# A change to a kernel

A Trainium2 kernel in Tile for eight cores. Each change is traced through the code before it is run; then its result is given, and at the end why.

## The reference

~~~python
import math
import jax, jax.numpy as jnp
from jax import lax
import numpy as np
D_MODEL = 1024
BATCH = 1
SEQ = 256
DEPTH = 2
N_EVEN = (DEPTH + 1) // 2
N_ODD = DEPTH // 2
D_FF = 2816
N_MOD = 9
EPS = 1e-6
ATT_HEADS = 4
ATT_QK_DIM = 64
ATT_V_DIM = 2 * ATT_QK_DIM
QK_COLS = ATT_HEADS * 2 * ATT_QK_DIM
ATT_WIDTH = ATT_HEADS * ATT_V_DIM
Q_BLOCK = 128
POOL_WINDOWS = (2, 4, 8, 16)
POOL_GROUPS = len(POOL_WINDOWS)
POOL_WIDTH = D_MODEL // 2
POOL_GROUP_DIM = POOL_WIDTH // POOL_GROUPS
AB_IN_WIDTH = 2 * QK_COLS + ATT_WIDTH + POOL_WIDTH
MIX_WIDTH = ATT_WIDTH + POOL_WIDTH
CONV_WIDTH = D_MODEL
CONV_K = 3
kernel_name = "hybrid_diffattn_pool_shortconv_macaron_adaln"
def rmsnorm(x, g):
    xf = x.astype(jnp.float32)
    y = xf * lax.rsqrt(jnp.mean(xf * xf, axis=-1, keepdims=True) + EPS)
    return (y * g.astype(jnp.float32)).astype(x.dtype)
def modulated_norm(x, g, shift, scale):
    return rmsnorm(x, g) * (1 + scale) + shift
def swiglu(h, wg, wu, wd):
    return (jax.nn.silu(h @ wg) * (h @ wu)) @ wd
def diff_attention(q1, q2, k1, k2, v, lam):
    b, h, s, _ = q1.shape
    nb = s // Q_BLOCK
    scale = ATT_QK_DIM ** -0.5
    kpos = jnp.arange(s)
    def blocks(q):
        return q.reshape(b, h, nb, Q_BLOCK, q.shape[-1]).transpose(2, 0, 1, 3, 4)
    def one_block(args):
        qa, qb, i = args
        qpos = i * Q_BLOCK + jnp.arange(Q_BLOCK)
        mask = kpos[None, :] <= qpos[:, None]
        def probs(q, k):
            sc = jnp.einsum('bhqd,bhkd->bhqk', q, k).astype(jnp.float32) * scale
            sc = jnp.where(mask, sc, -jnp.inf)
            return jax.nn.softmax(sc, axis=-1)
        w = probs(qa, k1) - lam * probs(qb, k2)
        return jnp.einsum('bhqk,bhkd->bhqd', w.astype(v.dtype), v)
    out = lax.map(one_block, (blocks(q1), blocks(q2), jnp.arange(nb)))
    return out.transpose(1, 2, 0, 3, 4).reshape(b, h, s, v.shape[-1])
def multiscale_pool(u, pool_w, pool_scale):
    b, s, _ = u.shape
    uf = u.astype(jnp.float32).reshape(b, s, POOL_GROUPS, POOL_GROUP_DIM)
    cs = jnp.cumsum(uf, axis=1)
    t = jnp.arange(s)
    outs = []
    for g, w in enumerate(POOL_WINDOWS):
        csg = cs[:, :, g]
        lagged = jnp.pad(csg, ((0, 0), (w, 0), (0, 0)))[:, :s]
        cnt = jnp.minimum(t + 1, w).astype(jnp.float32)[None, :, None]
        outs.append((csg - lagged) / cnt - uf[:, :, g])
    d = jnp.stack(outs, axis=2)
    y = jnp.einsum('bsgc,gcd->bsgd', d, pool_w.astype(jnp.float32))
    y = y.reshape(b, s, POOL_WIDTH) * pool_scale.astype(jnp.float32)
    return y.astype(u.dtype)
def attn_pool_mixer(h, layer_idx, w_in, qk_g, lq1, lk1, lq2, lk2, subln_g, pool_w, pool_scale, w_out):
    b, s, _ = h.shape
    proj = h @ w_in
    q, k, v, u = jnp.split(proj, [QK_COLS, 2 * QK_COLS, 2 * QK_COLS + ATT_WIDTH], axis=-1)
    q = rmsnorm(q.reshape(b, s, ATT_HEADS, 2, ATT_QK_DIM), qk_g[0]).transpose(0, 2, 3, 1, 4)
    k = rmsnorm(k.reshape(b, s, ATT_HEADS, 2, ATT_QK_DIM), qk_g[1]).transpose(0, 2, 3, 1, 4)
    v = v.reshape(b, s, ATT_HEADS, ATT_V_DIM).transpose(0, 2, 1, 3)
    lam_init = 0.8 - 0.6 * math.exp(-0.3 * layer_idx)
    f32 = jnp.float32
    lam = (jnp.exp(jnp.sum(lq1.astype(f32) * lk1.astype(f32)))
           - jnp.exp(jnp.sum(lq2.astype(f32) * lk2.astype(f32))) + lam_init)
    o = diff_attention(q[:, :, 0], q[:, :, 1], k[:, :, 0], k[:, :, 1], v, lam)
    o = rmsnorm(o, subln_g) * (1 - lam_init)
    o = o.transpose(0, 2, 1, 3).reshape(b, s, ATT_WIDTH)
    p = multiscale_pool(u, pool_w, pool_scale)
    return jnp.concatenate([o, p], axis=-1) @ w_out
def short_conv_mixer(h, w_in, conv_w, w_out):
    b_gate, c_gate, xin = jnp.split(h @ w_in, 3, axis=-1)
    v = c_gate * xin
    s = v.shape[1]
    vp = jnp.pad(v, ((0, 0), (CONV_K - 1, 0), (0, 0)))
    y = conv_w[0] * vp[:, 0:s]
    for j in range(1, CONV_K):
        y = y + conv_w[j] * vp[:, j:j + s]
    return (b_gate * y) @ w_out
def setup_float32(seed: int = 0) -> dict:
    key = jax.random.key(0)
    ks = jax.random.split(key, 24)
    f32 = jnp.float32
    def nrm(k, shape, scale):
        return jax.random.normal(k, shape, f32) * scale
    D = D_MODEL
    return {
        "x": nrm(ks[0], (BATCH, SEQ, D), 1.0),
        "c": nrm(ks[1], (BATCH, D), 1.0),
        "norm_g": 1.0 + nrm(ks[2], (DEPTH, 3, D), 0.05),
        "w_ada": nrm(ks[3], (DEPTH, D, N_MOD * D), D ** -0.5),
        "b_ada": nrm(ks[4], (DEPTH, N_MOD * D), 0.02),
        "ffn_wg": nrm(ks[5], (DEPTH, 2, D, D_FF), D ** -0.5),
        "ffn_wu": nrm(ks[6], (DEPTH, 2, D, D_FF), D ** -0.5),
        "ffn_wd": nrm(ks[7], (DEPTH, 2, D_FF, D), D_FF ** -0.5),
        "w_in_ab": nrm(ks[8], (N_EVEN, D, AB_IN_WIDTH), D ** -0.5),
        "qk_norm_g": 1.0 + nrm(ks[9], (N_EVEN, 2, ATT_QK_DIM), 0.05),
        "lambda_q1": nrm(ks[10], (N_EVEN, ATT_QK_DIM), 0.1),
        "lambda_k1": nrm(ks[11], (N_EVEN, ATT_QK_DIM), 0.1),
        "lambda_q2": nrm(ks[12], (N_EVEN, ATT_QK_DIM), 0.1),
        "lambda_k2": nrm(ks[13], (N_EVEN, ATT_QK_DIM), 0.1),
        "subln_g": 1.0 + nrm(ks[14], (N_EVEN, ATT_V_DIM), 0.05),
        "pool_w": nrm(ks[15], (N_EVEN, POOL_GROUPS, POOL_GROUP_DIM, POOL_GROUP_DIM), POOL_GROUP_DIM ** -0.5),
        "pool_scale": 1.0 + nrm(ks[16], (N_EVEN, POOL_WIDTH), 0.1),
        "w_out_ab": nrm(ks[17], (N_EVEN, MIX_WIDTH, D), MIX_WIDTH ** -0.5),
        "w_in_c": nrm(ks[18], (N_ODD, D, 3 * CONV_WIDTH), D ** -0.5),
        "conv_w": nrm(ks[19], (N_ODD, CONV_K, CONV_WIDTH), CONV_K ** -0.5),
        "w_out_c": nrm(ks[20], (N_ODD, CONV_WIDTH, D), CONV_WIDTH ** -0.5),
    }
def reference_float32(x, c, norm_g, w_ada, b_ada, ffn_wg, ffn_wu, ffn_wd, w_in_ab, qk_norm_g,
              lambda_q1, lambda_k1, lambda_q2, lambda_k2, subln_g, pool_w, pool_scale,
              w_out_ab, w_in_c, conv_w, w_out_c):
    b = x.shape[0]
    c_act = jax.nn.silu(c)
    for l in range(DEPTH):
        mod = (c_act @ w_ada[l] + b_ada[l]).reshape(b, N_MOD, 1, D_MODEL)
        sh1, sc1, g1, sh2, sc2, g2, sh3, sc3, g3 = [mod[:, i] for i in range(N_MOD)]
        h = modulated_norm(x, norm_g[l, 0], sh1, sc1)
        x = x + 0.5 * g1 * swiglu(h, ffn_wg[l, 0], ffn_wu[l, 0], ffn_wd[l, 0])
        h = modulated_norm(x, norm_g[l, 1], sh2, sc2)
        if l % 2 == 0:
            e = l // 2
            m = attn_pool_mixer(h, l, w_in_ab[e], qk_norm_g[e], lambda_q1[e], lambda_k1[e],
                                lambda_q2[e], lambda_k2[e], subln_g[e], pool_w[e],
                                pool_scale[e], w_out_ab[e])
        else:
            o = l // 2
            m = short_conv_mixer(h, w_in_c[o], conv_w[o], w_out_c[o])
        x = x + g2 * m
        h = modulated_norm(x, norm_g[l, 2], sh3, sc3)
        x = x + 0.5 * g3 * swiglu(h, ffn_wg[l, 1], ffn_wu[l, 1], ffn_wd[l, 1])
    return x
_drawn_inputs = setup_float32
def setup_float32(seed=0):
    import zlib
    import numpy as np
    out = dict(_drawn_inputs(seed))
    spreads = {}
    factors = {'qk_norm_g': 4.14, 'lambda_q1': 8.0, 'lambda_q2': 3.016, 'subln_g': 2.844}
    for name, (base, spread) in spreads.items():
        noise = np.random.default_rng([zlib.crc32(name.encode()), seed]).standard_normal(out[name].shape)
        drawn = base * np.exp(spread * noise) if base else spread * noise
        out[name] = __import__('jax').numpy.asarray(drawn.astype(out[name].dtype))
    for name, factor in factors.items():
        out[name] = (out[name] * factor).astype(out[name].dtype)
    return out
def setup_inputs():
    return {k: jnp.asarray(v).astype(jnp.bfloat16) for k, v in setup_float32(0).items()}
def reference(**inputs):
    out = reference_float32(**{k: v.astype(jnp.float32) for k, v in inputs.items()})
    return jax.tree.map(lambda v: v.astype(jnp.bfloat16), out)
~~~

## The kernel

This version passes the check below. Parts that the changes do not touch are left out, as marked.

~~~python
import math
import numpy as np
import ml_dtypes
import concourse.bass as bass
from concourse import mybir
BF = mybir.dt.bfloat16
F32 = mybir.dt.float32
ALU = mybir.AluOpType
AF = mybir.ActivationFunctionType
AX = mybir.AxisListType
GROUPS = [list(range(8))]
ALL = ("core_a", "core_b", "hbm")
# ... lines 13 to 48 left out
def kernel(tc, ins, outs):
# ... lines 50 to 54 left out
    with tc.sbuf_pool(name="wt", bufs=1) as W, tc.sbuf_pool(name="sb", bufs=2) as S, \
            tc.psum_pool(name="pu", bufs=3) as PU, tc.psum_pool(name="pd", bufs=1) as PD, \
# ... lines 57 to 81 left out
        def piece(us, out, in_, i=0):
            pieces.append((us, out, in_, i))
# ... lines 84 to 122 left out
        bank, last = [0.0], [None]
        def feed(us, ev=None):
            bank[0] += us
            last[0] = ev
            while pieces and bank[0] > 0.3:
                t, out, in_, _ = pieces.pop(0)
                d = ld(out=out, in_=in_)
                if ev is not None:
                    tc.add_manual_dep(d.ins, ev.ins.name, sync_dep, reason="load pacing")
                bank[0] -= t
        def need(*tiles):
            def waiting():
                return any(p_[1].tensor is t_[:].tensor or p_[1].tensor.name == t_[:].tensor.name
                           for p_ in pieces for t_ in tiles)
            while waiting():
                feed(max(0.0, 0.31 - bank[0]), last[0])
# ... lines 139 to 159 left out
        def start_chain(n, ev=None):
            while len(chain) < n:
# ... lines 162 to 165 left out
                elif ev is not None:
                    tc.add_manual_dep(d.ins, ev.ins.name, sync_dep, reason="load pacing")
                chain.append(d)
# ... lines 169 to 198 left out
        class Exchange:
# ... lines 200 to 202 left out
            def send(self, dst, src, kind, pattern):
                r = self.cc.sems[self.i]
                self.i += 1
                inc = self.cc.remote_dma_broadcast_einops(dst, src, remote_sem=r, **{kind: pattern})
                self.cc.wait_inc(r, inc, acquire=[dst])
                if self.i == len(self.cc.sems):
                    self.cm.__exit__(None, None, None)
        ex = [None]
        def allgather(dst, src):
            ex[0].send(dst, src, "repeat", "R p f -> S p R f")
        def alltoall(dst, src):
            ex[0].send(dst, src, "rearrange", "R p S f -> S p R f")
# ... lines 215 to 217 left out
        spin = PU.tile([128, 512], F32, tag="u", name="spin")
# ... lines 219 to 228 left out
        for hb in range(2):
# ... lines 230 to 259 left out
        def mods_mm(l, i0, i1):
            n = i1 - i0
            while any(p_[1].tensor.name == wa[l][:].tensor.name and p_[3] < i1 for p_ in pieces):
                feed(max(0.0, 0.31 - bank[0]), last[0])
            ps = PM.tile([128, 8, n, 2], F32, tag="m", name="mods")
            for i in range(n):
                for m in range(8):
                    col = (i0 + i) * 1024 + m * 128
                    mm(ps[:, m, i, :], wa[l][:, col:col + 128], chl[:, 8, :], start=True, stop=True)
            return ps
        def mods_pack(ps, dst, n):
            f = S.tile([128, 8, n], F32, tag=f"msum{n}", bufs=1, name="msum")
            V.tensor_reduce(f[:], ps[:], AX.X, ALU.add)
# ... lines 273 to 279 left out
            return [v] + derive(l, i0, i1, tmp[:])
        ST = ("A", "B")
        class Half:
            pass
        nop = lambda: None
        hv = [Half(), Half()]
        for h_ in hv:
            h_.msg, h_.rn, h_.yq, h_.rqs, h_.fq = None, [], [], [], []
        def open_ex(stream, what):
            dsts = []
            for w in what.split():
                if w[0] == "m":
                    dsts.append(mrcv[:])
                    continue
                h = hv["AB".index(w[1])]
                n = w[1]
                if w[0] == "r":
                    h.rn.append((S.tile([128, 8, 136], BF, tag="rcv" + n, name="rcv" + n), 128 + int(w[2:] or 0)))
                    dsts.append(h.rn[-1][0][:, :, 0:h.rn[-1][1]])
                elif w[0] == "q":
                    h.rqs.append(S.tile([128, 8, 64], BF, tag=f"rcvq{len(h.rqs)}", bufs=1, name="rcvq"))
                    dsts.append(h.rqs[-1][:])
                elif w[0] == "g":
                    h.fq.append(S.tile([64, 8, 128], BF, tag=f"finq{len(h.fq)}", bufs=1, name="finq"))
                    dsts.append(h.fq[-1][:])
                elif w[0] == "y":
                    h.yq.append(S.tile([128, 8, 131], BF, tag="y" + n, name="y" + n))
                    dsts.append(h.yq[-1][:])
                else:
                    h.fin = S.tile([128, 8, 128], BF, tag="y" + n, name="fin" + n)
                    dsts.append(h.fin[:])
            ex[0] = Exchange(stream, dsts)
        def y_sq(hb):
            h = hv[hb]
            h.sq = S.tile([128, 128], BF, tag="sq", name="sq")
            A.activation(h.sq[:], x32[:, hb, :], AF.Square)
        def y_msg(hb, l, s, eng):
            h = hv[hb]
            if h.msg is None:
                h.msg = S.tile([128, 131], BF, tag=f"ymsg{hb}", name="ymsg")
            (G if eng is A else V).tensor_copy(h.msg[:, 128:130], shv[l, s][:])
            if eng is A:
                return A.activation(h.msg[:, 0:128], x32[:, hb, :], AF.Copy, scale=avec[l, s][:])
            return V.tensor_scalar(h.msg[:, 0:128], x32[:, hb, :], avec[l, s][:], None, ALU.mult)
        def y_sp(hb):
            h = hv[hb]
            if h.msg is None:
                h.msg = S.tile([128, 131], BF, tag=f"ymsg{hb}", name="ymsg")
            h.sp = PM.tile([128, 1], F32, tag="m", name="sp")
            mm(h.sp[:], h.sq[:], ones[:, 0:1], start=True, stop=True)
        def y_ss(hb):
            h = hv[hb]
            h.ssev = V.tensor_scalar(h.msg[:, 130:131], h.sp[:], 1.0 / 1024, EPS / 8, ALU.mult, ALU.add)
        def y_sum(hb):
            y_sp(hb)
            y_ss(hb)
        def y_send(hb, us=1.4):
            h = hv[hb]
            h.yn = h.yq.pop(0)
            allgather(h.yn[:], h.msg[:])
            h.msg = None
            feed(us, h.ssev)
        def norm(hb):
            h = hv[hb]
            h.y = h.yn
            ss = S.tile([128, 1], F32, tag="ss")
            V.tensor_reduce(ss[:], h.y[:, :, 130], AX.X, ALU.add)
            h.rc = S.tile([128, 1], F32, tag=f"rc{hb}")
            nc.gpsimd.tensor_tensor(h.rc[:], ss[:], negh[:], ALU.pow)
        def norm_bcast(hb):
            h = hv[hb]
            rp = PM.tile([128, 128], F32, tag="m")
            mm(rp[:], h.rc[:].broadcast_to([128, 128]), identf[:], start=True, stop=True)
            h.rb = S.tile([128, 128], F32, tag=f"rb{hb}")
            A.copy(h.rb[:], rp[:])
        def rb2(hb, rows, n):
            return hv[hb].rb[0:rows].rearrange("p (o f) -> p o f", o=1).broadcast_to([rows, n, 128])
        bias_t = {(l, f): W.tile([128, 3, 2], F32, name=f"bu{l}{f}") for l in range(2) for f in range(2)}
        def up_mm(l, f, hb, mt, gi, alone=False, mid=None):
            h = hv[hb]
            n = 130 if hb == 0 else 128
            rows = 128 if mt < 2 else 96
            if gi == 0:
                h.ps[mt] = PU.tile([128, 2, 132], F32, tag="u", name="ups")
            elif alone:
                h.ps[mt] = PM.tile([128, 2, 132], F32, tag="m", name="ups")
            w = (wg, wu)[gi][l, f]
            need(w)
            for k in range(8):
                if k == 4 and mid is not None:
                    mid()
                mm(h.ps[mt][0:rows, 0 if alone else gi, 0:n], w[:, k, mt * 128:mt * 128 + rows], h.y[:, k, 0:n],
                   start=k == 0, stop=k == 7)
        def up_t(l, f, hb, mt, gi=None):
            h = hv[hb]
            rows = 128 if mt < 2 else 96
            b = bias_t[l, f]
            if gi != 1:
                h.t[mt] = S.tile([128, 2, 128], BF, tag="t", bufs=3, name="t")
                h.sg[mt] = S.tile([128, 128], BF, tag="sg", bufs=3, name="sg")
            t, ps = h.t[mt], h.ps[mt]
            def silu():
                A.activation(h.sg[mt][0:rows], t[0:rows, 0, :], AF.Silu, bias=b[0:rows, mt, 0:1])
            if gi is None:
                if hb == 0:
                    V.tensor_reduce(b[0:rows, mt, :], ps[0:rows, :, 128:130], AX.X, ALU.add)
                V.tensor_tensor(t[0:rows], ps[0:rows, :, 0:128], rb2(hb, rows, 2), ALU.mult)
                silu()
            else:
                if hb == 0:
                    V.tensor_reduce(b[0:rows, mt, gi:gi + 1], ps[0:rows, 0, 128:130], AX.X, ALU.add)
                V.tensor_tensor(t[0:rows, gi, :], ps[0:rows, 0, 0:128], h.rb[0:rows], ALU.mult)
                if gi == 0:
                    silu()
        def up_act(l, f, hb, mt):
            h = hv[hb]
# ... lines 396 to 409 stand in the diff
                mp = mods_mm(*mods)
# ... lines 411 to 423 stand in the diff
                    late()
                    if mods and not mods_late:
                        mods_pack(mp, snd[:, :, 128:128 + n], n // 2)
            if nxt is not None and nf:
                norm(nxt)
            V.tensor_copy(snd[:, 0:4, 0:128], dn[0][:])
            ev = A.copy(snd[:, 4:8, 0:128], dn[1][:])
            if nxt is not None and not nf:
                norm(nxt)
            def send():
                e = mods_pack(mods_mm(*mods), snd[:, :, 128:128 + n], n // 2) if mods_late else ev
                h.rcv, w_ = h.rn.pop(0)
                assert w_ == 128 + n
                alltoall(h.rcv[:, :, 0:128 + n], snd[:, :, 0:128 + n])
                feed(us, e)
            if mods_late:
                h.send = send
            else:
                send()
        def down_last(l, f, hb):
            h = hv[hb]
            w = wd[l, f]
            need(w)
            dn = [PD.tile([128, 8, 64], F32, tag=f"d{q}", name=f"d{q}") for q in range(2)]
            snd = [S.tile([128, 8, 64], BF, tag=f"sndq{q}", bufs=1, name="sndq") for q in range(2)]
            for k in range(3):
                rows = 128 if k < 2 else 96
                for c in range(2):
                    for m in range(8):
                        mm(dn[c][:, m, :], w[0:rows, k, m * 128:m * 128 + 128], h.act[0:rows, k, c * 64:c * 64 + 64],
                           start=k == 0 and m == 0, stop=k == 2, skip_group_check=True)
                if k == 1:
                    up_t(l, f, hb, 2, 1)
                    up_act(l, f, hb, 2)
            A.copy(snd[0][:], dn[0][:])
            alltoall(h.rqs[0][:], snd[0][:])
            V.tensor_copy(snd[1][:], dn[1][:])
            alltoall(h.rqs[1][:], snd[1][:])
        def final_half0(hb, c, n):
            hv[hb].fps = hv[hb].fps if c else []
            ps = fill("m", 128, n, "fps")[0:64]
            mm(ps, x32[:, hb, c * 64:c * 64 + 64], identf[:], start=True, stop=False)
            hv[hb].fps.append(ps)
        def final_half(hb, c):
            h = hv[hb]
            ps = h.fps[c]
            for r in range(8):
                mm(ps, h.rqs[c][:, r, :], dgl[:], start=False, stop=r == 7)
            msg = S.tile([64, 128], BF, tag=f"fmsg{c}", bufs=1, name="fmsg")
            V.tensor_copy(msg[:], ps)
            allgather(h.fq[c][:], msg[:])
        def out_half(hb, c):
            t0 = hb * 128 + c * 64
            ld(out=outs[0][0, t0:t0 + 64, :], in_=hv[hb].fq[c][:].rearrange("p r f -> p (r f)"))
        def update(l, s, hb, ps):
            V.scalar_tensor_tensor(x32[:, hb, :], ps, gvec[l, s][:], x32[:, hb, :], ALU.mult, ALU.add)
        def reduce(hb):
            h = hv[hb]
            h.ups = PM.tile([128, 512], F32, tag="m", name="rd")
            for r in range(8):
                mm(h.ups[:, 0:128], ident, h.rcv[:, r, 0:128], start=r == 0, stop=r == 7)
        def ffn_half(l, f, hb, red, upd, ym, ysum, ysend, opn, g_first=False, mods=None, get=(), hooks=(), nxt=None, us=2.8, late=lambda: None, red_late=False, nf=True, last=False):
            h = hv[hb]
            h.ps, h.t, h.sg = [None] * 3, [None] * 3, [None] * 3
            h.act = S.tile([128, 3, 128], BF, tag=f"act{hb}")
            hooks, get = list(hooks) + [nop] * 4, list(get) + [nop] * 5
            if g_first:
                norm(hb)
                y_msg(1, 0, 0, V)
                y_send(1, 0)
                opn()
                for mt in range(3):
                    up_mm(l, f, hb, mt, 0)
                norm_bcast(hb)
                hooks[0]()
                for mt in range(3):
                    if mt == 2:
                        up_t(l, f, hb, 2, 0)
                    up_mm(l, f, hb, mt, 1, mt == 2)
                    if mt < 2:
                        up_t(l, f, hb, mt)
                    if mt == 1:
                        up_act(l, f, hb, 0)
                up_act(l, f, hb, 1)
                down(l, f, hb, mods, nxt=nxt, us=us, mods_late=True)
                return
            if red_late:
                up_mm(l, f, hb, 0, 0, mid=hooks[0])
                up_mm(l, f, hb, 0, 1)
# ... lines 513 to 559 stand in the diff
        bv = W.tile([128, 1], F32, name="bv")
        lam1 = W.tile([128, 1], F32, name="lam1")
        lps = W.tile([128, 2], F32, name="lps")
        le = W.tile([128, 2], F32, name="le")
        gg = W.tile([128, 1], F32, name="gg")
        gs = W.tile([128, 1], F32, name="gs")
        def mix_params1():
            p2 = PM.tile([128, 32], BF, tag="m")
            T.transpose(p2[:], pr2[:], ident[0:32, 0:32])
            V.tensor_copy(par[:, 32:64], p2[:])
            pl = S.tile([128, 2], BF, tag="lam", bufs=1)
            lv = par[:, 39:43].rearrange("p (a b) -> p a b", b=2)
            V.tensor_tensor(pl[:], lv[:, :, 0], lv[:, :, 1], ALU.mult)
            V.tensor_tensor(gg[:], par[:, 37:38], par[:, 38:39], ALU.mult)
            V.tensor_scalar(gs[:], par[:, 36:37], 1.0 - LAM_INIT, None, ALU.mult)
            return pl
        def mix_params1b(pl):
            lp = PM.tile([128, 2], F32, tag="m")
            mm(lp[:], ones, pl[:], start=True, stop=True)
            V.tensor_copy(lps[:], lp[:])
        def mix_params2():
            A.preload_act_table_set("natural_log_exp_and_others")
        def mix_params3():
            V.scalar_tensor_tensor(coef[64:128], le[64:128, 1:2], -LAM_INIT, le[64:128, 0:1], ALU.add, ALU.subtract)
            V.tensor_tensor(lam1[:], le[:, 1:2], le[:, 0:1], ALU.subtract)
            V.tensor_scalar(lam1[:], lam1[:], 1.0 - LAM_INIT, None, ALU.add)
        def rs_ln(ss_ps, n, cols, tag):
            lnv = S.tile([128, cols], F32, tag=f"ln{tag}", name="lnv")
            A.activation(lnv[:], ss_ps, AF.Ln, scale=1.0 / n, bias=epst[:])
            return lnv
        def rs_exp(lnv, cols, tag):
            r = S.tile([128, cols], F32, tag=f"rs{tag}", name="rsv")
            A.activation(r[:], lnv[:], AF.Exp, scale=-0.5)
            return r
        def ab_qk(hb, ci, k0=0, k1=8):
            h = hv[hb]
            n = 130 if hb == 0 else 128
            need(wqk, wvu, wpool, tab)
            if ci == 1 and k0 == 0:
                h.qk = PU.tile([128, 2, 132], F32, tag="u", name="qk")
            for k in range(k0, k1):
                mm(h.qk[:, ci, 0:n], wqk[:, k, ci, :], h.y[:, k, 0:n], start=k == 0, stop=k == 7)
        def ab_vu(hb, k0=0, k1=8):
            h = hv[hb]
            if k0 == 0:
                h.vu = PU.tile([128, 256], F32, tag="u", name="vu")
            for k in range(k0, k1):
                mm(h.vu[:], h.y[:, k, 0:128], wvu[:, k].rearrange("p c n -> p (c n)"), start=k == 0, stop=k == 7)
        def ab_bias_mm():
            h = hv[0]
            h.bps = PM.tile([128, 2], F32, tag="m", name="bps")
            for k in range(8):
                mm(h.bps[:], wvu[:, k, 0, :], h.y[:, k, 128:130], start=k == 0, stop=k == 7)
        def ab_bias():
            V.tensor_reduce(bv[:], hv[0].bps[:], AX.X, ALU.add)
            V.tensor_tensor(bv[:], bv[:], lam1[:], ALU.mult)
        def ab_t(hb, us=0):
            h = hv[hb]
            if hb == 0:
                V.tensor_reduce(bqk[:], h.qk[:, :, 128:130], AX.X, ALU.add)
            t = h.qt = S.tile([128, 2, 128], F32, tag="qkt", name="qkt")
            feed(us, V.tensor_tensor(t[:], h.qk[:, :, 0:128], rb2(hb, 128, 2), ALU.mult))
            h.sqk = S.tile([128, 192], BF, tag="sqk", name="sqk")
            h.tq = S.tile([128, 64], F32, tag="tq", name="tq")
            V.tensor_scalar(h.tq[:], t[:, 0, bass.ds(j64, 64)], bqk[:, 0:1], None, ALU.add)
        def ab_t2(hb):
            h = hv[hb]
            A.activation(h.sqk[:, 64:192], h.qt[:, 1, :], AF.Square, bias=bqk[:, 1:2])
            A.activation(h.sqk[:, 0:64], h.tq[:], AF.Square)
        def ab_rs(hb, n):
            h = hv[hb]
            sp = fill("m", 192, n, "spq")
            mm(sp, blk, h.sqk[:], start=True, stop=True)
            h.rq = rs_exp(rs_ln(sp, 64, 192, "qk"), 192, "qk")
        def ab_qkn(hb):
            h = hv[hb]
            h.qh = S.tile([128, 64], F32, tag="qh", name="qh")
            V.scalar_tensor_tensor(kt[:, hb, :], h.qt[:, 1, :], bqk[:, 1:2], h.rq[:, 64:192], ALU.add, ALU.mult)
            V.scalar_tensor_tensor(h.qh[:], h.tq[:], gg[:], h.rq[:, 0:64], ALU.mult, ALU.mult)
        def ab_v(hb):
            h = hv[hb]
            V.tensor_scalar(vt[:, hb].rearrange("p c n -> p (c n)"), h.vu[:], h.rc[:], None, ALU.mult)
        def ab_sc(hb, n=0):
# ... lines 643 to 666 left out
        def ab_pool1(hb, n=0):
# ... lines 668 to 707 left out
        def ab_omsg(hb, us):
# ... lines 709 to 712 left out
            feed(us, ev)
        def ab_out2(hb):
            h = hv[hb]
            need(woab)
            h.ups = PM.tile([128, 512], F32, tag="m", name="rd")
            for k in range(8):
                part, hd = k // 4, k % 4
                mm(h.ups[:, 0:128], woab[:, k, :], h.rcv[:, 2 * hd:2 * hd + 2, part * 64:part * 64 + 64],
# ... lines 721 to 726 left out
        def c_proj(hb, mid=nop):
# ... lines 728 to 731 left out
            for gi, grp in enumerate(((1, 2), (0,))):
                ps = PU.tile([128, 2, 132], F32, tag="u", name="cps")
                h.cps.append(ps)
                for q, ci in enumerate(grp):
                    for k in range(8):
                        if q == 1 and k == 4:
                            norm_bcast(hb)
                        mm(ps[:, q, 0:n], wc[:, k, ci, :], h.y[:, k, 0:n], start=k == 0, stop=k == 7)
                    if q == 0:
                        mid()
                        mid = nop
        def c_t(hb, gi):
            h = hv[hb]
            ps, g0, ng = ((h.cps[0], 1, 2), (h.cps[1], 0, 1))[gi]
            if gi == 0:
                h.ct = S.tile([128, 3, 128], F32, tag="ct", name="ct")
            if hb == 0:
                V.tensor_reduce(bc[:, g0:g0 + ng], ps[:, 0:ng, 128:130], AX.X, ALU.add)
            V.tensor_tensor(h.ct[:, g0:g0 + ng, :], ps[:, 0:ng, 0:128], rb2(hb, 128, ng), ALU.mult)
            if gi == 0:
# ... lines 752 to 754 left out
            h = hv[hb]
            o = 2 + hb * 128
            V.scalar_tensor_tensor(vbuf[:, o:o + 128], h.ct[:, 1, :], bc[:, 1:2], h.xi[:], ALU.add, ALU.mult)
        def c_conv(hb):
            h = hv[hb]
            h.cv = PM.tile([128, 128], F32, tag="m", name="cv")
            o = hb * 128
            for jj in range(3):
                mm(h.cv[:], dcw[:, jj, :], vbuf[:, o + jj:o + jj + 128], start=jj == 0, stop=jj == 2)
        def c_omsg(hb):
            h = hv[hb]
            h.omsg = S.tile([128, 128], BF, tag=f"omsg{hb}", name="omsg")
            ev = V.scalar_tensor_tensor(h.omsg[:], h.ct[:, 0, :], bc[:, 0:1], h.cv[:], ALU.add, ALU.mult)
            h.rcv = h.rn.pop(0)[0]
            allgather(h.rcv[:, :, 0:128], h.omsg[:])
            feed((0, 2.5)[hb], ev)
        def c_out(hb):
            h = hv[hb]
            h.ups = PM.tile([128, 512], F32, tag="m", name="rd")
            if hb == 0:
                warm(h.ups[:], 2)
            for k in range(8):
                need(woc)
                mm(h.ups[:, 0:128], woc[:, k, :], h.rcv[:, k, 0:128], start=k == 0, stop=k == 7)
        dgl = W.tile([128, 128], BF, name="dgl")
        def final(hb, n):
            h = hv[hb]
            ps = fill("m", 128, n, "fps")
            mm(ps, x32[:, hb, :], identf[:], start=True, stop=False)
            for r in range(8):
                mm(ps, h.rcv[:, r, 0:128], dgl[:], start=False, stop=r == 7)
            msg = S.tile([128, 128], BF, tag=f"omsg{hb}")
            V.tensor_copy(msg[:], ps)
            allgather(h.fin[:], msg[:])
        class steps:
            def __init__(self, l, s, hb, mm_=reduce, eng=A, us=1.4):
                nl, ns = (l, s + 1) if s < 2 else (l + 1, 0)
                self.red = lambda: mm_(hb)
                def upd():
                    update(l, s, hb, hv[hb].ups[:, 0:128])
                    y_sq(hb)
                self.upd = upd
                self.ym = lambda: y_msg(hb, nl, ns, eng)
                self.ysum = lambda: y_sum(hb)
                self.ysend = lambda: y_send(hb, us)
            def all(self):
                return self.red, self.upd, self.ym, self.ysum, self.ysend
        def rget(l, i0, i1, hb):
            h = hv[hb]
            return mods_get(l, i0, i1, lambda: h.rcv[:, :, 128:128 + 2 * (i1 - i0)])
        mrcv = S.tile([128, 8, 8], BF, tag="mrcv", bufs=1)
        msnd = S.tile([128, 8, 8], BF, tag="msnd", bufs=1)
        def OE(stream, what):
            return lambda: open_ex(stream, what)
        def fill(tag, cols, n, name):
            t = PM.tile([128, 512], F32, tag=tag, name=name)
            warm(t[:], n)
            return t[:, 0:cols]
        open_ex("P", "yA yB")
        m0 = PU.tile([128, 2, 2], F32, tag="u")
        for hb in range(2):
            y_sq(hb)
        load_pr2()
        warm(spin[:], 2)
        for hb in range(2):
            y_sum(hb)
        T.transpose(pt_ps[:], pr1[:], ident[0:32, 0:32])
        V.tensor_copy(par[:, 0:32], pt_ps[:])
        for i in range(2):
            for t in range(8):
                mm(m0[:, i, :], w0c[:, t, i, :], chl[:, t, :], start=t == 0, stop=t == 7)
            if i == 0:
                warm(spin[:], 2)
        ms0 = S.tile([128, 2], F32, tag="ms0", bufs=1)
        V.tensor_reduce(ms0[:], m0[:], AX.X, ALU.add)
        for v in derive(0, 0, 2, ms0[:]):
            ev = v()
        start_chain(13, ev)
        y_msg(0, 0, 0, V)
        y_send(0, 0)
# ... lines 835 to 849 stand in the diff
        norm_bcast(0)
        ab_qk(0, 0, 4, 8)
        ab_vu(0)
        ab_bias_mm()
        ab_t(0)
        ab_t2(0)
        mix_params3()
        sB = steps(0, 0, 1)
        ab_rs(0, 0)
        sB.red()
        sB.upd()
        sB.ym()
        y_sp(1)
        ab_qkn(0)
        y_ss(1)
        y_send(1, 2.8)
        ab_bias()
        ab_v(0)
        ab_sc(0, 1)
        ab_pool1(0)
        ab_sm(0)
        ab_pool2(0)
        ab_pool3(0)
        ab_cm(0)
        ab_pool4(0)
        hv[1].y = hv[1].yn
        ab_qk(1, 1)
        norm(1)
        ab_wp(0, 0)
        ab_qk(1, 0)
        ab_op(0)
        norm_bcast(1)
        ab_t(1)
        ab_vu(1, 0, 4)
        ab_sp2(0)
        ab_t2(1)
        mp = mods_mm(0, 5, 9)
        ab_vu(1, 4, 8)
        ab_omsg(0, 2.2)
        mods_pack(mp, msnd[:], 4)
        alltoall(mrcv[:], msnd[:])
        ab_rs(1, 0)
        ab_v(1)
        ab_qkn(1)
        gA = mods_get(0, 5, 9, lambda: mrcv[:])
        for v in gA[:3]:
            v()
        sA = steps(0, 1, 0, ab_out2)
        fill("m", 128, 4, "hold")
        sA.red()
        ab_sc(1)
        sA.upd()
        gA[3]()
        sA.ym()
        ab_sm(1)
        ab_pool1(1)
        y_sp(0)
        y_ss(0)
        fill("m", 128, 3, "hold")
        y_send(0, 4.2)
        open_ex("Q", "rB yB")
        ab_pool2(1)
        ab_pool3(1)
        ab_cm(1)
        ab_pool4(1)
        fill("m", 128, 2, "hold")
        norm(0)
        ab_wp(1, 0)
        def h0():
            ab_op(1)
        def h1():
            ab_sp2(1)
            ab_omsg(1, 3.4)
        def h2():
            A.preload_act_table_set("silu_and_others")
        ffn_half(0, 1, 0, *steps(0, 1, 1, ab_out2, us=0.6).all(), OE("P", "rA6 yA"), mods=(1, 0, 3), hooks=(h0, h1, h2), nxt=1, red_late=True, nf=False)
        ffn_half(0, 1, 1, *steps(0, 2, 0).all(), OE("Q", "rB yB"), get=rget(1, 0, 3, 0), nxt=0)
        ffn_half(1, 0, 0, *steps(0, 2, 1).all(), OE("P", "rA4 yA"), mods=(1, 3, 5), nxt=1)
        ffn_half(1, 0, 1, *steps(1, 0, 0).all(), OE("Q", "rB8 rA yB yA"), mods=(1, 5, 9), get=rget(1, 3, 5, 0), nxt=0, us=2.0)
        c_proj(0)
        c_params()
        sB = steps(1, 0, 1)
        gB = rget(1, 5, 9, 1)
# ... lines 933 to 936 left out
        sB.red()
        c_omsg(0)
        sB.upd()
        sB.ym()
        fill("m", 128, 3, "hold")
        sB.ysum()
# ... lines 943 to 946 left out
        sA = steps(1, 1, 0, c_out)
        sA.red()
        sA.upd()
        norm(1)
        sA.ym()
        c_proj(1, lambda: (sA.ysum(), y_send(0, 2.0)))
        open_ex("P", "rB yB")
# ... lines 954 to 960 left out
        ffn_half(1, 1, 0, *steps(1, 1, 1, c_out).all(), OE("Q", "rA qB qB fA gB gB"), nxt=1, hooks=(c1,))
        ffn_half(1, 1, 1, nop, nop, nop, nop, nop, nop, last=True)
# ... lines 963 to 971 left out
~~~

## The check

Each version is built for the chip and then run in the instruction-level simulator with its race detector on. The run must end, and the outputs must be finite and agree with the reference within bounds. A version can fail by a data race, a semaphore race, a deadlock, NaN or inf, wrong values, a read of memory that it has not written, or a refusal by the build. The simulator fills memory that was never written with NaN and refuses most reads of bytes that still belong to an earlier tile. Tile gives a tile its slot at its first write; tiles of one tag take their slots in the order in which the code first writes them, while other ready work may be reordered; a deadlock over slots is found when the kernel is built.

## Change 1, to the kernel above

~~~diff
--- before.py
+++ after.py
@@ -396,14 +396,14 @@
             rows = 128 if mt < 2 else 96
             V.scalar_tensor_tensor(h.act[0:rows, mt, :], h.t[mt][0:rows, 1, :], bias_t[l, f][0:rows, mt, 1:2],
                                    h.sg[mt][0:rows], ALU.add, ALU.mult)
-        def down(l, f, hb, mods=None, ysum=lambda: None, ysend=lambda: None, nxt=None, us=2.8, late=lambda: None, mods_late=False, mp=None, y_late=False, nf=True):
+        def down(l, f, hb, mods=None, ysum=lambda: None, ysend=lambda: None, nxt=None, us=2.8, late=lambda: None, mods_late=False, mp=None, y_at=None, nf=True):
             h = hv[hb]
             w = wd[l, f]
             need(w)
             n = 2 * (mods[2] - mods[1]) if mods else 0
             snd = S.tile([128, 8, 136], BF, tag=f"snd{hb}")
             dn = [PD.tile([128, 4, 128], F32, tag=f"d{q}", name=f"d{q}") for q in range(2)]
-            if not y_late:
+            if y_at is None:
                 ysum()
                 ysend()
             if mods and not mods_late and mp is None:
@@ -411,13 +411,13 @@
             for k in range(3):
                 rows = 128 if k < 2 else 96
                 for m in range(8):
-                    if y_late and k == 1 and m == 4:
+                    if y_at == (k, m):
                         y_sp(1 - hb)
                     mm(dn[m // 4][:, m % 4, :], w[0:rows, k, m * 128:m * 128 + 128], h.act[0:rows, k, :],
                        start=k == 0 and m % 4 == 0, stop=k == 2, skip_group_check=True)
                 if k == 1:
                     up_t(l, f, hb, 2, 1)
-                    if y_late:
+                    if y_at is not None:
                         y_ss(1 - hb)
                         ysend()
                     up_act(l, f, hb, 2)
@@ -513,47 +513,61 @@
                 hooks[1]()
                 norm_bcast(hb)
                 hooks[2]()
+                if hb == 1:
+                    up_t(l, f, hb, 0)
                 up_mm(l, f, hb, 1, 0)
                 up_mm(l, f, hb, 1, 1)
-                up_t(l, f, hb, 0)
+                if hb == 0:
+                    up_t(l, f, hb, 0)
+                up_t(l, f, hb, 1)
+                up_act(l, f, hb, 0)
+                up_mm(l, f, hb, 2, 0)
+                up_t(l, f, hb, 2, 0)
+                up_act(l, f, hb, 1)
+                def fold():
+                    for g in get[:3]:
+                        g()
+                    red()
+                up_mm(l, f, hb, 2, 1, True, mid=fold if hb == 1 else None)
+                if hb == 0:
+                    fold()
+                mp = mods_mm(*mods) if mods else None
+                upd()
+                get[3]()
+                ym()
+                down(l, f, hb, mods, ysum, lambda: (ysend(), opn()), nxt, us, late, mp=mp, y_at=(hb, 4 - 4 * hb), nf=nf)
+                return
+            up_mm(l, f, hb, 0, 0)
+            hooks[0]()
+            up_mm(l, f, hb, 0, 1)
+            hooks[1]()
+            norm_bcast(hb)
+            up_t(l, f, hb, 0)
+            up_mm(l, f, hb, 1, 0)
+            up_mm(l, f, hb, 1, 1)
+            if last:
                 up_t(l, f, hb, 1)
                 up_act(l, f, hb, 0)
                 up_mm(l, f, hb, 2, 0)
                 up_t(l, f, hb, 2, 0)
                 up_act(l, f, hb, 1)
                 up_mm(l, f, hb, 2, 1, True)
-                mp = mods_mm(*mods) if mods else None
-                red()
-                upd()
-                ym()
-                down(l, f, hb, mods, ysum, lambda: (ysend(), opn()), nxt, us, late, mp=mp, y_late=True, nf=nf)
+                down_last(l, f, hb)
                 return
-            up_mm(l, f, hb, 0, 0)
-            hooks[0]()
-            up_mm(l, f, hb, 0, 1)
-            hooks[1]()
-            norm_bcast(hb)
-            hooks[3]()
-            up_t(l, f, hb, 0)
-            up_mm(l, f, hb, 1, 0)
-            hooks[2]()
-            up_mm(l, f, hb, 1, 1)
             for g in get[:3]:
                 g()
             red()
             up_t(l, f, hb, 1)
+            upd()
             get[3]()
-            upd()
             up_act(l, f, hb, 0)
-            up_act(l, f, hb, 1)
             ym()
             up_mm(l, f, hb, 2, 0)
+            up_mm(l, f, hb, 2, 1, True, mid=lambda: y_sp(1 - hb))
+            y_ss(1 - hb)
+            up_act(l, f, hb, 1)
             up_t(l, f, hb, 2, 0)
-            up_mm(l, f, hb, 2, 1, True)
-            if last:
-                down_last(l, f, hb)
-                return
-            down(l, f, hb, mods, ysum, lambda: (ysend(), opn()), nxt, us, late, nf=nf)
+            down(l, f, hb, mods, nop, lambda: (ysend(), opn()), nxt, us, late, nf=nf)
         kt = W.tile([128, 2, 128], F32, name="kt")
         vt = W.tile([128, 2, 2, 128], BF, name="vt")
         bqk = W.tile([128, 2], F32, name="bqk")
@@ -835,15 +849,12 @@
         def h00():
             A.activation(cf[:, 8:9], ccol[:], AF.Silu)
             split((chl[:, 8:9, 0], chl[:, 8:9, 1]), cf[:, 8:9])
+            mix_params1b(mix_params1())
+        def h01():
+            hv[0].send()
         warm(spin[:], 12)
         ffn_half(0, 0, 0, nop, nop, nop, nop, nop, OE("Q", "rA6 yA"), g_first=True, mods=(0, 2, 5), nxt=1, us=2.9, hooks=(h00,))
-        pl_ = []
-        def h01():
-            hv[0].send()
-            pl_.append(mix_params1())
-        def h02():
-            mix_params1b(pl_[0])
-        ffn_half(0, 0, 1, *steps(0, 0, 0, us=1.6).all(), OE("P", "rB yB rA m yA"), get=rget(0, 2, 5, 0), nxt=0, us=2.8, hooks=(h01, nop, h02), late=mix_params2)
+        ffn_half(0, 0, 1, *steps(0, 0, 0, us=1.6).all(), OE("P", "rB yB rA m yA"), get=rget(0, 2, 5, 0), nxt=0, us=2.8, hooks=(nop, h01), late=mix_params2, red_late=True)
         A.activation(le[:], lps[:], AF.Exp)
         ab_qk(0, 1)
         ab_qk(0, 0, 0, 4)
~~~

### Trace

1. The diff, hunk by hunk.
- `down`: `y_late` becomes `y_at`, a (k, m) pair. It moves `y_sp` (PM tag "m") within the down matmuls and gates `y_ss` and `ysend`.
- `down` loop: the test becomes `y_at == (k, m)`.
- `ffn_half`, red_late branch: now also serves hb == 1. It adds `fold` (gets and `red`), moves `mods_mm` after `red`, adds `get[3]()`, and passes `y_at=(hb, 4 - 4 * hb)`.
- `ffn_half`, last: gets its own branch ending in `down_last`.
- `ffn_half`, normal: `y_sp` becomes `mid` of `up_mm(2, 1)`, `y_ss` follows, and `up_t(..., 2, 0)` moves below that `up_mm`. `hooks[2]` and `hooks[3]` go; `ysum` becomes `nop`.
- Top level: `mix_params1b(mix_params1())` enters h00, `hv[0].send()` stays in h01, h02 goes, and `ffn_half(0, 0, 1)` becomes red_late.

2. `y_at`. For hb 0 it is (0, 4): `y_sp(1)` issues before matmul k=0, m=4. For hb 1 it is (1, 0): `y_sp(0)` issues before k=1, m=0. Both points lie ahead of `y_ss(1 - hb)`, which sits after the m loop of k=1, so `h.sp` exists on either path. `h.ssev`, which `y_send` passes to `feed`, is set by `y_ss` just before. The inserted matmul writes its own PSUM tile, and two live tiles never share a bank, so the open groups in d0/d1 keep their bits. Closed.

3. red_late with hb = 1, i.e. `ffn_half(0, 0, 1)`. Does the data folded in exist by then? `hv[0].send` comes from the first call, where `mods_late=True` stores it. `hooks[1]()` is h01, run after both mt 0 matmul sets. It sets `h.rcv` of half 0 and issues `alltoall`. `fold` runs at k == 4 of `up_mm(2, 1, True)`. The gets and `reduce(0)` read `hv[0].rcv`, assigned earlier in trace order. `rget` looks up `h.rcv` through a lambda, hence late. `upd` reads `ups` from `reduce`, `get[3]` follows, and `ym` uses the vectors for (0,1), with gets 0 to 3 all called ahead of it. The body of `mods_get` is left out. Closed as far as the lines show.

4. The same branch, PSUM slots. PM tag "m" is first written in the order rp, mods of the send, alone ups, rd, sp. rp is freed by `A.copy`, mods by its pack, rd by `update`. The alone ups is held until `up_t(..., 2, 1)` in `down` at k == 1. Can sp wait on a slot held by ups, with ups waiting on sp? For hb 1, `y_sp` issues at k=1, m=0. rd has been read by then through `upd`, which needs nothing from sp. For hb 0 (`ffn_half(0, 1, 0)`) the order is ups, rd, mods, sp; rd is freed by `update` before sp, while mods stays until its pack. The PM buffer count is left out, but the live tiles at sp are ups, mods and sp, as many as under the old order ups, mods, rd, sp. No cycle is visible.

5. red_late, mt 2: `up_mm(2, 0)`, `up_t(2, 0)`, `up_act(1)`, then `up_mm(2, 1, True)`. The gate is drained before `h.ps[2]` is reassigned. `up_t` for hb 1 at mt 0 comes after `norm_bcast`, so `h.rb` exists, and the bias was written by hb 0. Tag "t" holds three tiles, for mt 0, 1 and 2. Closed.

6. Top-level move. `mix_params1` reads `pr2`, loaded by `load_pr2()` earlier. Its `pl` reaches `mix_params1b` in one line, and `lps` is written before `A.activation(le[:], lps[:], AF.Exp)`. `mix_params2` still runs as `late`. `gg`, `gs` and `par` have the same writers, only earlier. Closed.

7. The last branch: `up_mm(2, 0)`, `up_t(2, 0)`, `up_act(1)`, `up_mm(2, 1, True)`, `down_last`. The gate is consumed first here too, and `down_last` does `up_t(2, 1)`. Skipping `get`, `red` and the rest is harmless: they are `nop`, and the old hooks were empty. Closed.

8. The normal branch serves (0,1,1), (1,0,0), (1,0,1) and (1,1,0). New order:
`up_mm(l, f, hb, 2, 0)`
`up_mm(l, f, hb, 2, 1, True, mid=lambda: y_sp(1 - hb))`
`y_ss(1 - hb)`, `up_act(l, f, hb, 1)`, `up_t(l, f, hb, 2, 0)`.
`y_sp` first: `ym` has run, so `h.msg` exists and `y_sq` came within `upd`. Its PSUM tile is distinct from the open ups tile, so its `start=True` clears no bit of that group. `y_ss` precedes `ysend` in `down`. That part holds.

9. Which tile does the moved `up_t(..., 2, 0)` read? In `up_mm` with gi 0: `h.ps[mt] = PU.tile([128, 2, 132], ...)`, and matmuls with `wg` fill `[:, 0, 0:n]`. With gi 1 and alone: `h.ps[mt] = PM.tile([128, 2, 132], ...)`, and matmuls with `wu` fill index `0 if alone else gi`, again 0. The name `h.ps[2]` is thus rebound before `up_t`. `up_t` takes `t, ps = h.t[mt], h.ps[mt]`, now the PM tile, and with gi = 0 computes `V.tensor_tensor(t[0:rows, gi, :], ps[0:rows, 0, 0:128], h.rb[0:rows], ALU.mult)`. So t[:, 0] receives the up projection, not the gate.

10. Is the gate recovered later? `down` calls `up_t(l, f, hb, 2, 1)` at k == 1; it writes t[:, 1] from the same PM tile. The PU gate tile has no reader left. For hb 0, `b[..., 2, 0]` is also reduced from the up tile's columns 128:130, and the hb 1 call of the same (l, f) reuses it. `silu` is fed the up value, so act for mt 2 becomes silu(u)*u instead of silu(g)*u on 96 of each core's 352 hidden rows, 27 percent of them.

11. Could this show as something other than wrong numbers? The PM tile is fully written in the columns read (0:n at index 0, n = 130 for hb 0), so there is no unwritten read. The reads on VectorE are of a Tile-tracked tile, so ordering is drawn. The unread gate tile is released after its writers. Everything stays finite.

12. Forecast. The folding and moved pool steps close. Step 9 is certain on every schedule: in four half-layers over a quarter of the hidden units are gated by the wrong projection. g and u are independent draws of similar size, so the error in x is large next to bf16 rounding. Nothing visible fails earlier at build or as a race.

Verdict before the run: it gives wrong values (chance of passing: 4 in 100).

### Result

The version gave wrong values.

~~~text
AssertionError: relative error 3.314516e-01 > 2e-2
assert 0.33145162192921573 < 0.02
~~~

## Trying a fix

Step 9 names the fault: the second `up_mm` rebinds `h.ps[2]`, so the late `up_t(l, f, hb, 2, 0)` reads up for gate. Step 10's silu(u)*u explains 3.314516e-01 against 2e-2. A read through `h.ps[2]` must precede the rebinding, as in the other branches.

~~~diff
--- before.py
+++ after.py
@@ -564,8 +564,8 @@
             ym()
             up_mm(l, f, hb, 2, 0)
+            up_t(l, f, hb, 2, 0)
             up_mm(l, f, hb, 2, 1, True, mid=lambda: y_sp(1 - hb))
             y_ss(1 - hb)
             up_act(l, f, hb, 1)
-            up_t(l, f, hb, 2, 0)
             down(l, f, hb, mods, nop, lambda: (ysend(), opn()), nxt, us, late, nf=nf)
         kt = W.tile([128, 2, 128], F32, name="kt")
~~~

With `up_t` first, `h.ps[2]` is still the PU gate tile, and the later call in `down` reads the PM up tile. Tags "t" and "sg" keep three tiles for three slots, and no PM tile is added. The remaining risk is that wrong values hid a second fault, such as `upd()` now running before `get[3]()`, whose body is left out; the same order already stands at top level for `gA`, so a pass is likely. Chance of passing: 91 in 100.

The patched version passed the check.

The pass confirms that `up_t(l, f, hb, 2, 0)` works before the second `up_mm`. The patch cures the fault: the gate tile is read while `h.ps[2]` still names it. It gives up one part of the change, the gate's drain after `y_ss` and `up_act(l, f, hb, 1)`; `y_sp` as `mid` and the red_late path remain. The simulator also accepts `upd()` before `get[3]()`. The patched version was not run on a chip.

## Why change 1 failed

The rule is that of plain Python: `t, ps = h.t[mt], h.ps[mt]` takes whichever tile the attribute names when the line is traced. It comes from the code, since the message names no line. Before the change, `up_t(l, f, hb, 2, 0)` stood ahead of the `alone` call, and that position alone kept the gate tile under the name. A chip would compute the same wrong product (not run).

The trace in hindsight. The forecast was right, and step 9 decided it; step 10 showed that no later line recovers the gate.

Step 4 is false in "rp, mods of the send, alone ups, rd, sp": `hooks[1]()` sends before `norm_bcast(hb)`, so mods precedes rp. Step 10's "becomes silu(u)*u" fails for (0,1,1): there the up product meets the correct gate bias, written by the red_late call (0,1,0). Step 12 counts four half-layers with the wrong gate, correctly, but leaves out that (1,1,1) reuses the wrong bias from (1,1,0).

Steps 3 and 4 rested on left-out lines, the body of `mods_get` and the PM count. The patched version passes with the red_late orders kept, which settles them for the simulator.

To carry over. When a change moves a read of a tile held in a shared Python attribute past another call, check whether that call rebinds the attribute: Tile orders accesses to the tile the name holds when traced, and cannot tell that it is the wrong tile.
